# A change to a kernel

A Trainium2 kernel in raw Bass for eight cores. Each change is traced through the code before it is run; then its result is given, and at the end why.

## The inputs

From the reference program:

~~~python
D_MODEL = 1024
BATCH = 32
SEQ = 2048
DEPTH = 2
HEAD_DIM = 64
A_HEADS = 6
A_KV_HEADS = 2
B_HEADS = 6
B_KV_HEADS = 2
C_HEADS = 4
C_Q_RANK = 256
C_KV_RANK = 128
C_NOPE_DIM = 64
C_ROPE_DIM = 32
C_V_DIM = 64
C_QK_DIM = C_NOPE_DIM + C_ROPE_DIM
D_FF = 2816
GRID_W = 64
Q_BLOCK = 128
WINDOW = 128
NUM_BUCKETS = 32
MAX_DISTANCE = 128
ROPE_THETA = 10000.0
ADA_CHUNKS = 9
EPS = 1e-6
NEG_INF = -1e30
A_Q_W = A_HEADS * HEAD_DIM
A_KV_W = A_KV_HEADS * HEAD_DIM
B_Q_W = B_HEADS * HEAD_DIM
B_KV_W = B_KV_HEADS * HEAD_DIM
IN_SIZES = (A_Q_W, A_KV_W, A_KV_W, B_Q_W, B_KV_W, B_KV_W,
            C_Q_RANK, C_KV_RANK, C_ROPE_DIM, D_MODEL, D_MODEL, D_MODEL)
IN_COLS = (A_Q_W + 2 * A_KV_W + B_Q_W + 2 * B_KV_W
           + C_Q_RANK + C_KV_RANK + C_ROPE_DIM + 3 * D_MODEL)
kernel_name = 'hybrid_gated_mixer_encoder'
def setup_inputs(seed: int = 0) -> dict:
    key = jax.random.key(seed)
    ks = jax.random.split(key, 32)
    L, D = DEPTH, D_MODEL
    def nrm(k, shape, scale):
        return jax.random.normal(k, shape, jnp.float32) * scale
    def gain(k, shape):
        return 1.0 + 0.05 * jax.random.normal(k, shape, jnp.float32)
    return {
        'x': nrm(ks[0], (BATCH, SEQ, D), 1.0),
        'c': nrm(ks[1], (BATCH, D), 1.0),
        'ada_w': nrm(ks[2], (L, D, ADA_CHUNKS * D), 0.5 * D ** -0.5),
        'ada_b': nrm(ks[3], (L, ADA_CHUNKS * D), 0.02),
        'norm_ffn1': gain(ks[4], (L, D)),
        'ffn1_w_gu': nrm(ks[5], (L, D, 2 * D_FF), D ** -0.5),
        'ffn1_w_down': nrm(ks[6], (L, D_FF, D), D_FF ** -0.5),
        'norm_mix': gain(ks[7], (L, D)),
        'w_in': nrm(ks[8], (L, D, IN_COLS), D ** -0.5),
        'a_q_norm': gain(ks[9], (L, HEAD_DIM)),
        'a_k_norm': gain(ks[10], (L, HEAD_DIM)),
        'b_sink': nrm(ks[11], (L, B_HEADS), 1.0),
        'rel_bias': nrm(ks[12], (NUM_BUCKETS, B_HEADS), 0.5),
        'c_q_lat_norm': gain(ks[13], (L, C_Q_RANK)),
        'c_w_q_up': nrm(ks[14], (L, C_Q_RANK, C_HEADS * C_QK_DIM), C_Q_RANK ** -0.5),
        'c_kv_lat_norm': gain(ks[15], (L, C_KV_RANK)),
        'c_w_kv_up': nrm(ks[16], (L, C_KV_RANK, C_HEADS * (C_NOPE_DIM + C_V_DIM)), C_KV_RANK ** -0.5),
        'w_br_a': nrm(ks[17], (L, A_Q_W, D), A_Q_W ** -0.5),
        'w_br_b': nrm(ks[18], (L, B_Q_W, D), B_Q_W ** -0.5),
        'w_br_c': nrm(ks[19], (L, C_HEADS * C_V_DIM, D), (C_HEADS * C_V_DIM) ** -0.5),
        'w_out': nrm(ks[20], (L, D, D), D ** -0.5),
        'norm_ffn2': gain(ks[21], (L, D)),
        'ffn2_w_gu': nrm(ks[22], (L, D, 2 * D_FF), D ** -0.5),
        'ffn2_w_down': nrm(ks[23], (L, D_FF, D), D_FF ** -0.5),
        'final_norm': gain(ks[24], (D,)),
    }
~~~

## The kernel

This version passes the check below. Parts that the changes do not touch are left out, as marked.

~~~python
import collections
import numpy as np
import concourse.bass as bass
import concourse.mybir as mybir
from concourse.bass_utils import run_bass_kernel_spmd
F32 = mybir.dt.float32
BF16 = mybir.dt.bfloat16
AF = mybir.ActivationFunctionType
ALU = mybir.AluOpType
D = 1024
S = 2048
KC = 8
FF = 2816
FC = 22
TT = 512
NT = 4
L = 2
EPS = 1e-6
IN_COLS = 4768
NCORES = 8
class Res:
    __slots__ = ("name", "lw", "rd")
    def __init__(self, name):
        self.name = name
        self.lw = None
        self.rd = {}
class Chan:
    def __init__(self, name):
        self.name = name
        self.n = 0
        self.sem = None
class Prog:
    ENG = ("pe", "act", "dve", "pool", "sp")
    def __init__(self, nc, serialize=False):
        self.nc = nc
        self.ops = []
        self.serialize = serialize
        self.eng = {"pe": nc.tensor, "act": nc.scalar, "dve": nc.vector,
                    "pool": nc.gpsimd, "sp": nc.sync}
        self.chans = []
        self.nact = 0
    def chan(self, name):
        c = Chan(name)
        self.chans.append(c)
        return c
    def op(self, eng, fn, reads=(), writes=(), chan=None):
        idx = len(self.ops)
        if eng == "act":
            self.nact += 1
        deps = set()
        rkey = ("c", id(chan)) if chan is not None else eng
        for r in reads:
            if r.lw is not None:
                deps.add((r.lw, True))
        for w in writes:
            if w.lw is not None:
                pw = self.ops[w.lw]
                if not (chan is not None and pw["chan"] is chan and pw["eng"] == eng):
                    deps.add((w.lw, False))
            for k, i in w.rd.items():
                deps.add((i, False))
        if self.serialize and idx > 0:
            deps.add((idx - 1, True))
        for r in reads:
            r.rd[rkey] = idx
        for w in writes:
            w.lw = idx
            w.rd = {}
        ordn = None
        if chan is not None:
            chan.n += 1
            ordn = chan.n
        self.ops.append(dict(eng=eng, fn=fn, deps=deps, chan=chan, ordn=ordn, sig=False))
        return idx
    def emit(self, final_chans=()):
# ... lines 76 to 89 left out
        sem = {e: nc.alloc_semaphore("s_" + e) for e in ("pe", "act", "dve", "pool")}
        for c in self.chans:
            c.sem = nc.alloc_semaphore("c_" + c.name)
# ... lines 93 to 96 left out
        for i, o in enumerate(ops):
            e = o["eng"]
            E = self.eng[e]
# ... lines 100 to 123 left out
        for c in final_chans:
            nc.sync.wait_ge(c.sem, 16 * c.n)
        self.stats = dict(n_ops=len(ops), n_wait=nwait, cnt=dict(cnt))
        return self.stats
def fm(v):
    v = np.asarray(v, np.float32)
    return np.ascontiguousarray(v.reshape(-1, 128).T)
SM = {}
# ... lines 132 to 140 left out
CF_COLS = 1536
SM_COLS = _o
def pack_smalls(inp):
    sm = np.zeros((128, SM_COLS), np.float32)
    def put(key, arr):
        o, w = SM[key]
        assert arr.shape == (128, w), (key, arr.shape)
        sm[:, o:o + w] = arr
    for l in range(L):
# ... lines 150 to 153 left out
        put(("aqn", l), np.tile(np.asarray(inp["a_q_norm"][l], np.float32), 2).reshape(128, 1))
        put(("akn", l), np.tile(np.asarray(inp["a_k_norm"][l], np.float32), 2).reshape(128, 1))
# ... lines 156 to 162 left out
HD = 64
A_SCALE = HD ** -0.5
C_SCALE = 96 ** -0.5
JOB_W = {"gu": 2048, "dn": 1408, "mg0": 2048, "mg1": 2048, "wo": 2048, "kv1": 2048, "kv2": 2048, "kv3": 1792,
         "q1": 2048, "q2": 2048, "q3": 2048, "q4": 2048, "q5": 768}
JOB_N = {"gu": 2 * FC, "dn": 2 * KC * 2, "mg0": KC, "mg1": KC, "wo": 4, "kv1": 1, "kv2": 1, "kv3": 1,
         "q1": 1, "q2": 1, "q3": 1, "q4": 1, "q5": 1}
NCAST = 4
CAST_AHEAD = 4
class Pool:
    def __init__(self, name, bufs):
        self.free = collections.deque((b, Res("%s%d" % (name, i))) for i, b in enumerate(bufs))
    def alloc(self):
        return self.free.popleft()
    def release(self, item):
        self.free.append(item)
class Ring:
    def __init__(self, prog, name, slots, plan, load):
        self.slots = [(s, Res("%s%d" % (name, i)), prog.chan("%s%d" % (name, i))) for i, s in enumerate(slots)]
        self.plan = plan
        self.log = []
        self.load = load
        self.n = [0, 0]
        self.d = [0, 0]
        self.pair = False
        self.rel = 0
        self.loaded = 0
    def start(self):
        if self.plan:
            for _ in range(min(len(self.slots), len(self.plan))):
                self._next()
    def _next(self):
        if self.loaded < len(self.plan):
            key = self.plan[self.loaded]
            self.load(key, *self.slots[self.loaded % len(self.slots)])
            self.loaded += 1
    def set_pair(self, on):
        if on:
            self.n[1], self.d[1] = self.n[0], self.d[0]
        else:
            assert self.n[0] == self.n[1] and self.d[0] == self.d[1]
        self.pair = on
    def use(self, key, sid=0):
        i = self.n[sid]
        self.n[sid] += 1
        if i == len(self.log):
            self.log.append(key)
        assert self.log[i] == key, (self.log[i], key)
        if self.plan:
            assert self.plan[i] == key and i < self.loaded, (key, i, self.loaded)
        s = self.slots[i % len(self.slots)]
        return s[0], s[1]
    def done(self, sid=0):
        self.d[sid] += 1
        lim = min(self.d) if self.pair else self.d[0]
        while self.rel < lim:
            self.rel += 1
            if self.plan:
                self._next()
class Ctx:
    pass
def build(n_seq=4):
    nc = bass.Bass("TRN2", target_bir_lowering=False)
    D_ = {}
    def din(name, shape):
        D_[name] = nc.dram_tensor(name, shape, F32, kind="ExternalInput").ap()
# ... lines 229 to 235 left out
    WB = {}
    for k, w in JOB_W.items():
        din("w_" + k, [L * JOB_N[k], 128, w])
        WB[k] = nc.dram_tensor("b_" + k, [L * JOB_N[k], 128, w], BF16).ap()
    out_d = nc.dram_tensor("out", [n_seq * NT, 128, KC * TT], F32, kind="ExternalOutput").ap()
    tb_d = nc.dram_tensor("tb_scratch", [6, 512], BF16)
    xs_d = nc.dram_tensor("xs", [2, NT, 128, KC * TT], F32).ap()
    hs_d = nc.dram_tensor("hs", [2, NT, 128, KC * TT], BF16).ap()
    os_d = nc.dram_tensor("os", [2, NT, 128, KC * TT], BF16).ap()
    T = {}
    def sb(name, cols, dt=BF16):
        T[name] = nc.alloc_sbuf_tensor(name + "_sb", [128, cols], dt)
        return T[name]
# ... lines 249 to 267 left out
    MODW = 72 * n_seq
# ... lines 269 to 273 left out
    sb("esink", L * 6, F32)
# ... lines 275 to 283 left out
    banks = [nc.alloc_psum_tensor("bank%d" % i, [128, TT], F32) for i in range(8)]
    plan = None
    for _ in range(2):
        P = Prog(nc)
# ... lines 288 to 290 left out
def program(P, n_seq, D_, WB, T, banks, tb_d, xs_d, hs_d, os_d, out_d, plan):
    MODW = 72 * n_seq
# ... lines 293 to 301 left out
    def issue_cast(key):
        kind, i = key
        ch, cres = cast_ch[cast_state["issued"] % NCAST]
        cast_state["issued"] += 1
        wres[key] = Res("wb")
        P.op("pool", lambda E: E.dma_start(out=WB[kind][i], in_=D_["w_" + kind][i]), reads=[cres, tick], writes=[wres[key], cres], chan=ch)
    def load_job(key, slot, res, ch):
        kind, i = key
        if kind == "ada":
            dst = slot[:, 0:2 * KC * 128].bitcast(F32)
            P.op("sp", lambda E: E.dma_start(out=dst, in_=D_["ada"][i]), writes=[res], chan=ch)
            return
        n = cast_idx[key]
        while cast_state["issued"] < min(n + 1 + CAST_AHEAD, len(cast_order)):
            issue_cast(cast_order[cast_state["issued"]])
        P.op("sp", lambda E: E.dma_start(out=slot[:, 0:JOB_W[kind]], in_=WB[kind][i]), reads=[wres[key]], writes=[res], chan=ch)
# ... lines 318 to 320 left out
    def use(ring, key, sid=0):
        if key[0] != "ada" and key not in cast_seen:
            cast_seen[key] = 1
            new_plan["cast"].append(key)
        if plan and sid == 0 and ring is crng:
            credit[0] += credit[1]
            while credit[0] >= 1.0:
                credit[0] -= 1.0
                if cast_state["issued"] < len(cast_order):
                    issue_cast(cast_order[cast_state["issued"]])
        return ring.use(key, sid)
    PA = Pool("pa", banks[0:5])
    PC = Pool("pc", banks[5:8])
    ct = Pool("ct", [T["ct%d" % i] for i in range(3)])
    at = Pool("at", [T["at%d" % i] for i in range(5)])
    st = Pool("st", [T["st%d" % i] for i in range(6)])
    owner = {}
# ... lines 338 to 341 left out
    def bank(own):
        oth = PC if own is PA else PA
        if solo[0] and (not own.free or len(oth.free) > len(own.free)):
            return oth.alloc()
        return own.alloc()
    def unbank(b):
        owner[id(b[1])].release(b)
    cres = Res("consts")
    mres = Res("mods")
    ebres = Res("EB")
# ... lines 352 to 365 left out
    qCr = [Res("qC%d" % j) for j in range(4)]
    oor = [[Res("oo") for _h in range(2)] for _j in range(KC)]
    xsr = [[[Res("xs%d" % t) for _h in range(2)] for t in range(NT)] for _i in range(2)]
    tabr = [Res("tab%d" % i) for i in range(2)]
# ... lines 370 to 372 left out
    for ci in range(2):
        C = Ctx()
        C.sid = ci
        C.X2 = T["X"][:] if ci == 0 else T["X1"]
        act2 = T["act"][:] if ci == 0 else T["act1"]
        C.X = C.X2.rearrange("p (c t) -> p c t", c=KC)
        C.ACT = act2.rearrange("p (f t) -> p f t", f=FC)
        C.Y2 = act2[:, 0:16 * TT].bitcast(F32)
        C.Y = C.Y2.rearrange("p (c t) -> p c t", c=KC)
        C.xr = [Res("x%d_%d" % (ci, c)) for c in range(KC)]
        C.ar = [Res("act%d_%d" % (ci, f)) for f in range(FC)]
        C.own = PC if ci == 0 else PA
        C.ct = ct if ci == 0 else at
        if ci == 0:
            for f in (17, 19, 21):
# ... lines 388 to 390 left out
        else:
            C.mt = at
        mgv = T["mg"][:].rearrange("p (c t) -> p c t", c=4)
        mgr = [Res("mg%d" % c) for c in range(4)]
# ... lines 395 to 399 left out
        C.oich = P.chan("oin%d" % ci)
        C.O2 = T["Oi"] if ci == 0 else T["Oo"]
        C.O = C.O2[:].rearrange("p (c t) -> p c t", c=KC)
        C.oir = [Res("oi%d_%d" % (ci, c)) for c in range(KC)]
# ... lines 404 to 411 left out
    qC = T["qC"].rearrange("p (c t) -> p c t", c=4)
    Oo = T["Oo"][:].rearrange("p (c t) -> p c t", c=KC)
    smalls, condT, ones, epsb, EB, esink = T["smalls"], T["condT"], T["ones"], T["epsb"], T["EB"], T["esink"]
    RA, BONES = T["cbf"][:, 0:128], T["cbf"][:, 128:256]
    mods = T["mods"]
    tabs = [T["tab%d" % i][:].rearrange("p (a t) -> p a t", a=2) for i in range(2)]
    def smcol(key, c=0, n=1):
        o, _ = SM[key]
        return smalls[:, o + c:o + c + n]
    def pe(fn, ns, reads, writes):
        cost[0] += ns
        tick.lw = P.op("pe", fn, reads=reads, writes=writes)
    NS512 = 216.0
    def init():
        for nm in ("cT", "smalls"):
            P.op("sp", lambda E, nm=nm: E.dma_start(out=T[nm][:], in_=D_[nm]), writes=[cres], chan=constch)
        P.op("dve", lambda E: E.memset(ones[:], 1.0), writes=[cres])
        P.op("dve", lambda E: E.memset(epsb[:], EPS), writes=[cres])
        P.op("act", lambda E: E.activation(out=condT[:], in_=T["cT"][:], func=AF.Silu), reads=[cres], writes=[cres])
    ebst = {}
    kvres = kAr + kBr + [r for h in kCr for r in h] + vABr[0] + vABr[1] + vCr + qAr + qBr + qCr
    def init_a():
        cf = T["Oi"][:, 0:2 * CF_COLS].bitcast(F32)
        cfr = C0.oir
        P.op("sp", lambda E: E.dma_start(out=cf, in_=D_["cf"]), writes=cfr, chan=P.chan("cf"))
        P.op("dve", lambda E: E.tensor_copy(out=RA, in_=cf[:, 0:128]), reads=cfr, writes=[cres])
        P.op("dve", lambda E: E.tensor_copy(out=BONES, in_=cf[:, 256:384]), reads=cfr, writes=[cres])
        jt = at.alloc()
        jrev = jt[0][:, 0:64].bitcast(BF16)
        ebst["jrev"] = (jt, jrev)
        P.op("dve", lambda E: E.tensor_copy(out=jrev, in_=cf[:, 1408:1536]), reads=cfr, writes=[jt[1]])
        for l in range(L):
            P.op("act", lambda E, l=l: E.activation(out=esink[:, l * 6:(l + 1) * 6], in_=smcol(("sink", l), 0, 6), func=AF.Exp),
                 reads=[cres], writes=[cres])
        b = bank(PA)
        pe(lambda E, b=b: E.matmul(b[0][0:6, 0:512], lhsT=smcol(("relb", 0), 0, 6)[0:32, :], rhs=cf[0:32, 384:896], start=True, stop=True),
           0, [cres] + cfr, [b[1]])
        tb = at.alloc()
        P.op("act", lambda E, b=b: E.activation(out=tb[0][0:6, :], in_=b[0][0:6, 0:512], func=AF.Exp), reads=[b[1]], writes=[tb[1]])
        unbank(b)
        tbb = st.alloc()
        P.op("dve", lambda E: E.tensor_tensor(out=tbb[0][0:6, :], in0=tb[0][0:6, :], in1=cf[0:6, 896:1408], op=ALU.mult),
             reads=[tb[1]] + cfr, writes=[tbb[1]])
        at.release(tb)
        ebst["tb"] = Res("tbd")
        P.op("sp", lambda E: E.dma_start(out=tb_d.ap(), in_=tbb[0][0:6, :]), reads=[tbb[1]], writes=[ebst["tb"]], chan=P.chan("ebc"))
        st.release(tbb)
    def init_b():
        ebst["s"] = []
        for h in range(6):
            src = bass.AP(tensor=tb_d, offset=h * 512, ap=[[1, 128], [1, 384]])
            s1 = st.alloc()
            P.op("sp", lambda E, s1=s1, src=src: E.dma_start(out=s1[0][:, 0:384], in_=src), reads=[ebst["tb"]], writes=[s1[1]], chan=P.chan("eb%d" % h))
            ebst["s"].append(s1)
    def init_c():
        jt, jrev = ebst["jrev"]
        for h in range(6):
            s1 = ebst["s"][h]
            b = bank(PA)
            pe(lambda E, b=b, s1=s1: E.matmul(b[0][:, 0:384], lhsT=jrev, rhs=s1[0][:, 0:384], start=True, stop=True),
               0, [s1[1], jt[1]], [b[1]])
            st.release(s1)
            P.op("act", lambda E, b=b, h=h: E.activation(out=EB[:, h * 384:(h + 1) * 384], in_=b[0][:, 0:384], func=AF.Copy),
                 reads=[b[1]], writes=[ebres])
            unbank(b)
        at.release(jt)
    def kv_from_ctx():
        w = C1.xr + C1.ar + kvres
        P.op("dve", lambda E: E.memset(T["kA"][:, 0:2], 0.0), writes=w)
        P.op("pool", lambda E: E.memset(T["vAB"], 1.0), writes=vABr[0] + vABr[1])
        P.op("pool", lambda E: E.memset(T["vC"], 1.0), writes=vCr)
        P.op("dve", lambda E: E.memset(T["kC"], 0.0), writes=[r for h in kCr for r in h])
        P.op("pool", lambda E: E.memset(T["qC"], 0.0), writes=qCr)
    def ctx_from_kv():
        P.op("dve", lambda E: E.memset(T["kA"][:, 0:2], 0.0), writes=C1.xr + C1.ar + C1.oir + kvres + [r for x in oor for r in x])
    def mA(l, m, s, c):
        b = l * MODW + ((3 * m + 1) * 8 + c) * n_seq + s
        return mods[:, b:b + 1]
    def mG(l, m, s, c):
        b = l * MODW + ((3 * m + 2) * 8 + c) * n_seq + s
        return mods[:, b:b + 1]
    def mB(l, m, s, c):
        b = l * MODW + (3 * m * 8 + c) * n_seq + s
        return mods[:, b:b + 1]
    ada_jobs = [(l, m, j) for l in range(L) for m in range(3) for j in range(24)]
    ada_state = dict(n=[0, 0])
    def ada_step(sid=0):
        if ada_state["n"][0] >= len(ada_jobs) and sid == 0 or ada_state["n"][sid] >= len(ada_jobs):
# ... lines 500 to 506 left out
        W = slot[:, 0:2 * KC * 128].bitcast(F32).rearrange("p (k j) -> p k j", k=KC)
        b = bank(PC)
        for k in range(KC):
            pe(lambda E, b=b, W=W, k=k: E.matmul(b[0][:, 0:n_seq], lhsT=W[:, k, :], rhs=condT[:, k * n_seq:(k + 1) * n_seq],
                                                 start=(k == 0), stop=(k == KC - 1)), 0, [res, cres], [b[1]])
        crng.done()
        c0 = l * MODW + (m * 24 + j) * n_seq
        P.op("dve", lambda E: E.tensor_scalar(out=mods[:, c0:c0 + n_seq], in0=b[0][:, 0:n_seq], scalar1=smcol(("adab", l), m * 24 + j), scalar2=None, op0=ALU.add),
             reads=[b[1], cres], writes=[mres])
        unbank(b)
        if j == 23:
# ... lines 518 to 520 left out
            for s in range(n_seq):
                P.op("dve", lambda E, s=s: E.scalar_tensor_tensor(
                    out=mv[:, (3 * m + 1) * 8:(3 * m + 2) * 8, s], in0=mv[:, (3 * m + 1) * 8:(3 * m + 2) * 8, s], scalar=1.0, in1=smcol(gk, 0, KC),
                    op0=ALU.add, op1=ALU.mult), reads=[mres, cres], writes=[mres])
                P.op("dve", lambda E, s=s: E.tensor_scalar(
                    out=mv[:, (3 * m + 2) * 8:(3 * m + 3) * 8, s], in0=mv[:, (3 * m + 2) * 8:(3 * m + 3) * 8, s], scalar1=rw, scalar2=None, op0=ALU.mult),
                    reads=[mres], writes=[mres])
    def load_x(C, src, rd):
        for hf in range(2):
            c0 = hf * 4
            P.op("pool", lambda E, c0=c0: E.dma_start(out=C.X2[:, c0 * TT:(c0 + 4) * TT], in_=src[:, c0 * TT:(c0 + 4) * TT]),
                 reads=rd[hf:hf + 1], writes=C.xr[c0:c0 + 4], chan=C.xlch[hf])
    def store_x(C, par, t):
        for hf in range(2):
            c0 = hf * 4
            P.op("pool", lambda E, c0=c0: E.dma_start(out=xs_d[par, t][:, c0 * TT:(c0 + 4) * TT], in_=C.X2[:, c0 * TT:(c0 + 4) * TT]),
                 reads=C.xr[c0:c0 + 4], writes=[xsr[par][t][hf]], chan=C.xsch[hf])
    def store_h(par, t, h):
        P.op("pool", lambda E: E.dma_start(out=hs_d[par, t], in_=h[2][:]), reads=h[1], writes=[hsr[par][t]], chan=hsch[t % 2])
    def load_h(nm, par, t):
        h = hbuf[nm]
        P.op("sp" if nm == "hB" else "pool", lambda E: E.dma_start(out=h[2][:], in_=hs_d[par, t]), reads=[hsr[par][t]], writes=h[1], chan=hch[nm])
        return h
    def load_o(C, par, t):
        P.op("pool", lambda E: E.dma_start(out=C.O2[:], in_=os_d[par, t]), reads=osr[par][t], writes=C.oir, chan=C.oich)
    def square(C, h, c):
        P.op("act", lambda E: E.activation(out=h[0][:, c, :], in_=C.X[:, c, :], func=AF.Square), reads=[C.xr[c]], writes=[h[1][c]])
    def sum_mm(b, h, c):
        pe(lambda E: E.matmul(b[0][:], lhsT=ones[:], rhs=h[0][:, c, :], start=(c == 0), stop=(c == KC - 1)), NS512, [h[1][c], cres], [b[1]])
    def rstd_of(b, nr, nd, tp):
        r = tp.alloc()
        P.op("act", lambda E: E.activation(out=r[0][0:nr, :], in_=b[0][0:nr, :], func=AF.Ln, bias=epsb[0:nr, :], scale=1.0 / nd),
             reads=[b[1], cres], writes=[r[1]])
        P.op("act", lambda E: E.activation(out=r[0][0:nr, :], in_=r[0][0:nr, :], func=AF.Exp, scale=-0.5), reads=[r[1]], writes=[r[1]])
        return r
    def apply_norm(C, b, l, m, s, h):
# ... lines 557 to 559 left out
        for c in range(KC):
            tf = C.ct.alloc()
            P.op("dve", lambda E, tf=tf, c=c: E.tensor_tensor(out=tf[0][:], in0=C.X[:, c, :], in1=r[0][:], op=ALU.mult),
                 reads=[C.xr[c], r[1]], writes=[tf[1]])
# ... lines 564 to 568 left out
    def norm_from_x(C, l, m, s, h):
        b = bank(C.own)
        for c in range(KC):
            square(C, h, c)
            yield ("b", 600)
        yield ("b", 1000)
        for c in range(KC):
            sum_mm(b, h, c)
        yield from apply_norm(C, b, l, m, s, h)
    def x_update(C, h, dc, b, gl, gm, s):
        P.op("dve", lambda E: E.scalar_tensor_tensor(out=C.X[:, dc, :], in0=b[0][:], scalar=mG(gl, gm, s, dc), in1=C.X[:, dc, :], op0=ALU.mult, op1=ALU.add),
             reads=[b[1], C.xr[dc], mres], writes=[C.xr[dc]])
        square(C, h, dc)
    def ffn(C, l, which, s, h, fill=None):
        m = 0 if which == 0 else 2
        for f in range(FC):
            slot, res = use(crng, ("gu", (l * 2 + which) * FC + f), C.sid)
            W = slot[:].rearrange("p (k g j) -> p k g j", k=KC, g=2)
# ... lines 587 to 610 left out
        for dc in range(KC):
            b = bank(C.own)
            for a in range(2):
                slot, res = use(crng, ("dn", ((l * 2 + which) * KC + dc) * 2 + a), C.sid)
                W = slot[:, 0:1408].rearrange("p (f j) -> p f j", f=11)
# ... lines 616 to 632 left out
    def merge_blocks(C, l, h):
        for dc in range(KC):
# ... lines 635 to 638 left out
            BR = s1[:, 1024:2048].rearrange("p (c j) -> p c j", c=8)
# ... lines 640 to 675 left out
        def __init__(self, C, l, h):
            self.g = merge_blocks(C, l, h)
            self.n = 0
            self.mid = False
        def step(self):
            c0 = cost[0]
            self.mid = next(self.g) != "blk"
            if not self.mid:
                self.n += 1
            return cost[0] - c0
    def whole(F):
        while F is not None and F.mid:
            F.step()
            yield None
    def fill_run(F, ns, lim):
        left = ns
        while F is not None and left > 0 and F.n < min(lim, KC):
            left -= F.step() / 0.72
            yield None
        if left > 200:
            yield ("b", left)
    def filled(gen, F, lim):
        while True:
            try:
                r = next(gen)
            except StopIteration as e:
                return e.value
            if r is not None and r[0] == "raw":
                yield ("b", r[1])
            elif r is not None:
                yield from fill_run(F, r[1], lim)
            else:
                yield None
    def merge_out(C, l, s, h):
        sb_ = bank(C.own)
        yield ("raw", 1500)
        for q in range(4):
            slot, res = use(crng, ("wo", l * 4 + q), C.sid)
            W = slot[:].rearrange("p (c k j) -> p c k j", c=2, k=KC)
# ... lines 715 to 731 left out
    def final_norm(C, b, s, t):
        r = rstd_of(b, 128, D, C.ct)
        unbank(b)
        for c in range(KC):
            P.op("dve", lambda E, c=c: E.scalar_tensor_tensor(out=C.Y[:, c, :], in0=C.X[:, c, :], scalar=smcol(("fin", 0), c), in1=r[0][:], op0=ALU.mult, op1=ALU.mult),
                 reads=[C.xr[c], r[1], cres], writes=[C.ar[2 * c], C.ar[2 * c + 1]])
            yield ("b", 800)
        C.ct.release(r)
        P.op("pool", lambda E: E.dma_start(out=out_d[s * NT + t], in_=C.Y2), reads=C.ar[0:16], chan=C.ych)
    def head(C, s, t, h, fill=None, pre=False, F=None):
        if not pre:
            load_x(C, D_["x"][s * NT + t], [])
        yield from fill_run(F, 12000, 4)
        yield from filled(norm_from_x(C, 0, 0, s, h), F, 4)
        yield from whole(F)
        b = yield from filled(ffn(C, 0, 0, s, h, fill), F, KC)
        yield from filled(apply_norm(C, b, 0, 1, s, h), F, KC)
        store_x(C, s % 2, t)
        store_h(s % 2, t, h)
    def heads(s, fill):
        for t in range(NT):
            yield from head(C0, s, t, hbuf["hC%d" % (t % 2)], fill)
    def chain(C, s, l, t, h, F=None, nxt=None):
        par = s % 2
        if F is None:
            F = Filler(C, l, h)
# ... lines 758 to 760 left out
        G = nxt() if nxt else None
# ... lines 762 to 781 left out
    def begin(s, l, t):
        assert plan is None or osn.get((s, l, t)) == 2
        h = load_h("hC%d" % (t % 2), s % 2, t)
        load_o(C0, s % 2, t)
        return Filler(C0, l, h)
    def chains(s, l, after):
        par = s % 2
        if carry[0] is None:
            F = begin(s, l, 0)
            yield ("b", 8000)
        else:
            F = carry[0]
        for t in range(NT):
            load_x(C0, xs_d[par, t], xsr[par][t])
            nx = (s, l, t + 1) if t + 1 < NT else after and (after[0], after[1], 0)
            F = yield from chain(C0, s, l, t, hbuf["hC%d" % (t % 2)], F, nx and (lambda nx=nx: begin(*nx)))
        carry[0] = F
    def chain_one(C, s, l, t):
        par = s % 2
        h = load_h("hC%d" % C.sid, par, t)
        load_o(C, par, t)
        load_x(C, xs_d[par, t], xsr[par][t])
        yield ("b", 8000)
        yield from chain(C, s, l, t, h)
    tabst = dict(i=0)
    def load_tab(which, tt):
        i = tabst["i"]
        tabst["i"] = 1 - i
        P.op("sp", lambda E: E.dma_start(out=T["tab%d" % i][:], in_=D_[which][tt]), writes=[tabr[i]], chan=tabch[i])
        return tabs[i], tabr[i]
# ... lines 812 to 826 left out
    def proj_mm(b, M, W, res, tt):
        for k in range(KC):
            pe(lambda E, k=k: E.matmul(b[0][0:M, :], lhsT=W[:, k, :], rhs=HB[:, k, :], start=(k == 0), stop=(k == KC - 1)),
               NS512, [res, HBr[k]], [b[1]])
    def qk_item(W, res, tt, dst, dres, gain, tab, done=None):
        b = bank(PA)
        proj_mm(b, 128, W, res, tt)
# ... lines 834 to 848 left out
        yield ("b", 1500)
        rope(q, 128, tab, [(slice(0, 128), dst, dres)])
        st.release(q)
    def rope(q, nr, tab, outs):
        tb, tbr = tab()
        b3 = bank(PA)
        pe(lambda E: E.matmul(b3[0][0:nr, :], lhsT=RA[0:nr, 0:nr], rhs=q[0][0:nr, :], start=True, stop=True), NS512, [q[1], cres], [b3[1]])
        t1, t2 = at.alloc(), at.alloc()
        P.op("dve", lambda E: E.tensor_tensor(out=t1[0][0:nr, :], in0=q[0][0:nr, :], in1=tb[0:nr, 0, :], op=ALU.mult), reads=[q[1], tbr], writes=[t1[1]])
        P.op("dve", lambda E: E.tensor_tensor(out=t2[0][0:nr, :], in0=b3[0][0:nr, :], in1=tb[0:nr, 1, :], op=ALU.mult), reads=[b3[1], tbr], writes=[t2[1]])
        unbank(b3)
        for (sl, dst, dres) in outs:
            P.op("dve", lambda E, sl=sl, dst=dst: E.tensor_tensor(out=dst, in0=t1[0][sl, :], in1=t2[0][sl, :], op=ALU.add),
                 reads=[t1[1], t2[1]], writes=[dres])
        at.release(t1)
        at.release(t2)
    def copy_item(W, res, tt, dst, dres, done=None):
        b = bank(PA)
        proj_mm(b, 128, W, res, tt)
        if done:
            done()
        P.op("act", lambda E: E.activation(out=dst, in_=b[0][:], func=AF.Copy), reads=[b[1]], writes=[dres])
        unbank(b)
        yield None
    evn = [0]
    def vevict(dst, b, wr):
        src = b[0][:, 0:256].rearrange("p (m h j) -> p m h j", m=2, h=2)
        for m in range(2):
            P.op("dve", lambda E, m=m: E.tensor_copy(out=dst[:, m], in_=src[:, m]), reads=[b[1]], writes=[wr[m]])
    def vview(v, i):
        return v[:, :, i, :].rearrange("p m (x j) -> p m x j", j=64)[:, :, 0:3:2, :]
    def v_item(W, res, i):
        b = bank(PA)
        o = (i % 4) * 128
        for k in range(KC):
            pe(lambda E, k=k: E.matmul(b[0][:, 0:256], lhsT=HB[:, k, o:o + 128], rhs=W[:, k, :], start=(k == 0), stop=(k == KC - 1)),
               NS512 / 2, [res, HBr[k]], [b[1]])
        vevict(vview(vAB, i), b, [vABr[0][i], vABr[1][i]])
        unbank(b)
        yield None
    def ckv_item(l, slot, res, tt, tab):
        W = slot[:, 0:1280].rearrange("p (k j) -> p k j", k=KC)
        bl = bank(PA)
        proj_mm(bl, 128, W[:, :, 0:128], res, tt)
        sq = st.alloc()
        P.op("act", lambda E: E.activation(out=sq[0][:], in_=bl[0][:], func=AF.Square), reads=[bl[1]], writes=[sq[1]])
        br = bank(PA)
        proj_mm(br, 32, W[:, :, 128:160], res, tt)
        kr = st.alloc()
        P.op("act", lambda E: E.activation(out=kr[0][0:32, :], in_=br[0][0:32, :], func=AF.Copy), reads=[br[1]], writes=[kr[1]])
        unbank(br)
        yield None
        b2 = bank(PA)
        pe(lambda E: E.matmul(b2[0][:], lhsT=ones[:], rhs=sq[0][:], start=True, stop=True), NS512, [sq[1], cres], [b2[1]])
        st.release(sq)
        r = rstd_of(b2, 128, 128, at)
        unbank(b2)
        kvn = st.alloc()
        P.op("dve", lambda E: E.scalar_tensor_tensor(out=kvn[0][:], in0=bl[0][:], scalar=smcol(("ckvn", l)), in1=r[0][:], op0=ALU.mult, op1=ALU.mult),
             reads=[bl[1], r[1], cres], writes=[kvn[1]])
        at.release(r)
        unbank(bl)
        sl = slice(tt * TT, (tt + 1) * TT)
# ... lines 912 to 914 left out
        for p in range(2):
            b = bank(PA)
            pe(lambda E, b=b, p=p: E.matmul(b[0][:], lhsT=slot[:, 1280 + p * 128:1280 + (p + 1) * 128], rhs=kvn[0][:], start=True, stop=True),
               NS512, [res, kvn[1]], [b[1]])
            P.op("act", lambda E, b=b, p=p: E.activation(out=kC[0:64, 2 * p, sl], in_=b[0][0:64, :], func=AF.Copy), reads=[b[1]], writes=[kCr[2 * p][tt]])
            P.op("dve", lambda E, b=b, p=p: E.tensor_copy(out=kC[0:64, 2 * p + 1, sl], in_=b[0][64:128, :]), reads=[b[1]], writes=[kCr[2 * p + 1][tt]])
            unbank(b)
# ... lines 922 to 930 left out
    def lazy_tab(which, tt):
        c = []
        def get():
            if not c:
                c.append(load_tab(which, tt))
            return c[0]
        return get
    def load_item(par, tt, first):
        load_h("hB", par, tt)
        yield ("b", 14000 if first else 12000)
    def kv(s, l):
        par = s % 2
        s1, r1 = use(prng, ("kv1", l))
        s2, r2 = use(prng, ("kv2", l))
        s3, r3 = use(prng, ("kv3", l))
        W1 = s1[:].rearrange("p (k j) -> p k j", k=KC)
        W2 = s2[:].rearrange("p (k j) -> p k j", k=KC)
        items = []
        for tt in range(NT):
            sl = slice(tt * TT, (tt + 1) * TT)
            ta, tc = lazy_tab("ropeA", tt), lazy_tab("ropeC", tt)
            items.append(load_item(par, tt, tt == 0))
            items.append(ckv_item(l, s3, r3, tt, tc))
            items.append(qk_item(W1[:, :, 0:128], r1, tt, kA[:, sl], kAr[tt], smcol(("akn", l)), ta))
            items.append(copy_item(W1[:, :, 128:256], r1, tt, kB[:, sl], kBr[tt]))
            for i in range(4):
                items.append(v_item(W2, r2, tt * 4 + i))
        yield from rr_run(items, 3)
        for _ in range(3):
            prng.done()
    def onorm(ob, sink, outs):
        c = [at.alloc(), at.alloc()]
        for h in range(2):
            P.op("dve", lambda E, h=h: E.tensor_copy(out=c[h][0][:], in_=ob[h][0][:]), reads=[ob[h][1]], writes=[c[h][1]])
            unbank(ob[h])
        def fin():
            tf = at.alloc()
            for h in range(2):
                d = 64 if h == 0 else 0
                kw = {} if sink is None else dict(bias=sink(h, d), scale=1.0)
                P.op("act", lambda E, h=h, d=d, kw=kw: E.activation(out=tf[0][d:d + 64, :], in_=c[h][0][d:d + 64, :], func=AF.Ln, **kw),
                     reads=[c[h][1], cres], writes=[tf[1]])
            P.op("act", lambda E: E.activation(out=tf[0][:], in_=tf[0][:], func=AF.Exp, scale=-1.0), reads=[tf[1]], writes=[tf[1]])
            for h in range(2):
                d = 64 if h == 0 else 0
                o = 64 - d
                dst, dres = outs[h]
                P.op("dve", lambda E, h=h, d=d, o=o, dst=dst: E.tensor_tensor(out=dst, in0=c[h][0][o:o + 64, :], in1=tf[0][d:d + 64, :], op=ALU.mult),
                     reads=[c[h][1], tf[1]], writes=[dres])
            for x in c:
                at.release(x)
            at.release(tf)
        return fin
    def vsel(v, m, i, h):
        return v[:, m, i, h * 64:h * 64 + 128]
    def dense(groups, scale, pair):
        ng = len(groups)
        seq = [(g, kc) for g in range(ng) for kc in range(16)]
        pend = []
        late = []
        obs = {}
        def emit_S(g, kc):
            out = []
            for h in range(2):
                q, qr, k, kr, v, vr, dst = groups[g][h]
                b = bank(PA)
                pe(lambda E, b=b, k=k, q=q, kc=kc: E.matmul(b[0][:], lhsT=k(kc), rhs=q, start=True, stop=True), NS512 / 2 if pair else NS512,
                   [kr(kc), qr], [b[1]])
                out.append(b)
            ps = []
            for h in range(2):
                p = st.alloc()
                b = out[h]
                P.op("act", lambda E, b=b, p=p: E.activation(out=p[0][:], in_=b[0][:], func=AF.Exp, scale=scale), reads=[b[1]], writes=[p[1]])
                unbank(b)
                ps.append(p)
            return ps
        def emit_PV(g, kc, ps):
            if kc == 0:
                obs[g] = [bank(PA), bank(PA)]
            for h in range(2):
                q, qr, k, kr, v, vr, dst = groups[g][h]
                ob = obs[g][h]
                p = ps[h]
                pe(lambda E, ob=ob, p=p, v=v, kc=kc: E.matmul(ob[0][:], lhsT=v(kc), rhs=p[0][:], start=(kc == 0), stop=(kc == 15)),
                   NS512, [vr(kc), p[1]], [ob[1]])
                st.release(p)
            if kc == 15:
                late.append(onorm(obs.pop(g), None, [groups[g][h][6] for h in range(2)]))
        for (g, kc) in seq:
            pend.append((g, kc, emit_S(g, kc)))
            yield None
            if late:
                late.pop(0)()
            if len(pend) > 1:
                emit_PV(*pend.pop(0))
                yield None
        while pend:
            emit_PV(*pend.pop(0))
            yield None
        while late:
            late.pop(0)()
    def window(l, tt):
        kcs = [kc for kc in range(4 * tt - 1, 4 * tt + 5) if 0 <= kc < 16]
        seq = [(j, kc) for j in range(3) for kc in kcs]
        pend = []
        late = []
        obs = {}
        def emit_S(j, kc):
            qb0 = max(kc - 1, 4 * tt)
            qb1 = min(kc + 1, 4 * tt + 3)
            n = (qb1 - qb0 + 1) * 128
            c0 = (qb0 - 4 * tt) * 128
            e0 = (qb0 - (kc - 1)) * 128
            bs = []
            for h in range(2):
                b = bank(PA)
                pe(lambda E, b=b, h=h: E.matmul(b[0][:, 0:n], lhsT=kB[h * 64:(h + 1) * 64, kc * 128:(kc + 1) * 128], rhs=qB[h * 64:(h + 1) * 64, j, c0:c0 + n],
                                                start=True, stop=True), n / 4.8, [kBr[kc // 4], qBr[j]], [b[1]])
                bs.append(b)
            ps = []
            for h in range(2):
                b = bs[h]
                f = at.alloc()
                p = st.alloc()
                e = (j + 3 * h) * 384 + e0
                P.op("act", lambda E, b=b, f=f: E.activation(out=f[0][:, 0:n], in_=b[0][:, 0:n], func=AF.Exp, scale=A_SCALE), reads=[b[1]], writes=[f[1]])
                P.op("dve", lambda E, f=f, p=p, e=e: E.tensor_tensor(out=p[0][:, 0:n], in0=f[0][:, 0:n], in1=EB[:, e:e + n], op=ALU.mult),
                     reads=[f[1], ebres], writes=[p[1]])
                unbank(b)
                at.release(f)
                ps.append(p)
            return (ps, c0, n)
        def emit_PV(j, kc, info):
            ps, c0, n = info
            first, last = kc == kcs[0], kc == kcs[-1]
            if first:
                obs[j] = [bank(PA), bank(PA)]
            for h in range(2):
                ob = obs[j][h]
                p = ps[h]
                pe(lambda E, ob=ob, p=p, h=h: E.matmul(ob[0][:, c0:c0 + n], lhsT=vsel(vAB, 1, kc, h), rhs=p[0][:, 0:n], start=first, stop=last, skip_group_check=True),
                   n / 2.4, [vABr[1][kc], p[1]], [ob[1]])
                st.release(p)
            if last:
                def sink(h, d):
                    o = l * 6 + j + 3 * h
                    return esink[d:d + 64, o:o + 1]
                late.append(onorm(obs.pop(j), sink, [(Oo[h * 64:(h + 1) * 64, 3 + j, :], oor[3 + j][h]) for h in range(2)]))
        for (j, kc) in seq:
            pend.append((j, kc, emit_S(j, kc)))
            yield None
            if late:
                late.pop(0)()
            if len(pend) > 2:
                emit_PV(*pend.pop(0))
                yield None
        while pend:
            emit_PV(*pend.pop(0))
            yield None
        while late:
            late.pop(0)()
    def cq_item(l, W4, r4, tt, tab, done4):
        bl = []
        sqs = []
        for c in range(2):
            b = bank(PA)
            proj_mm(b, 128, W4[:, c], r4, tt)
            sq = st.alloc()
            P.op("act", lambda E, b=b, sq=sq: E.activation(out=sq[0][:], in_=b[0][:], func=AF.Square), reads=[b[1]], writes=[sq[1]])
            bl.append(b)
            sqs.append(sq)
        done4()
        yield None
        b2 = bank(PA)
        for c in range(2):
            pe(lambda E, c=c: E.matmul(b2[0][:], lhsT=ones[:], rhs=sqs[c][0][:], start=(c == 0), stop=(c == 1)), NS512, [sqs[c][1], cres], [b2[1]])
            st.release(sqs[c])
        r = rstd_of(b2, 128, 256, at)
        unbank(b2)
        qn = []
        for c in range(2):
            q = st.alloc()
            P.op("dve", lambda E, c=c, q=q: E.scalar_tensor_tensor(out=q[0][:], in0=bl[c][0][:], scalar=smcol(("cqn", l), c), in1=r[0][:], op0=ALU.mult, op1=ALU.mult),
                 reads=[bl[c][1], r[1], cres], writes=[q[1]])
            unbank(bl[c])
            qn.append(q)
        at.release(r)
        yield None
        s5, r5 = use(prng, ("q5", l))
        W5 = s5[:, 0:768].rearrange("p (c j) -> p c j", c=2)
        def up(o):
            b = bank(PA)
            for c in range(2):
                pe(lambda E, c=c: E.matmul(b[0][:], lhsT=W5[:, c, o:o + 128], rhs=qn[c][0][:], start=(c == 0), stop=(c == 1)), NS512, [r5, qn[c][1]], [b[1]])
            return b
        b = up(256)
        kr = st.alloc()
        P.op("act", lambda E, b=b: E.activation(out=kr[0][:], in_=b[0][:], func=AF.Copy), reads=[b[1]], writes=[kr[1]])
        unbank(b)
        for p in range(2):
            b = up(p * 128)
            P.op("act", lambda E, b=b, p=p: E.activation(out=qC[0:64, 2 * p, :], in_=b[0][0:64, :], func=AF.Copy), reads=[b[1]], writes=[qCr[2 * p]])
            P.op("dve", lambda E, b=b, p=p: E.tensor_copy(out=qC[0:64, 2 * p + 1, :], in_=b[0][64:128, :]), reads=[b[1]], writes=[qCr[2 * p + 1]])
            unbank(b)
# ... lines 1136 to 1141 left out
    def attn(s, l, tt, tabs2):
# ... lines 1143 to 1146 left out
        def chunk(key, c):
            if key not in lazy:
                sl_, rr_ = use(prng, (key, l))
                lazy[key] = (sl_[:].rearrange("p (c k j) -> p c k j", c=2, k=KC), rr_)
            return lazy[key]
        def q_item(j):
            V, rr_ = chunk("q%d" % (j // 2 + 1), j % 2)
            done = prng.done if j % 2 else None
            if j < 3:
                yield from qk_item(V[:, j % 2], rr_, tt, qA[:, j, :], qAr[j], gain, ta, done)
            else:
                yield from copy_item(V[:, j % 2], rr_, tt, qB[:, j - 3, :], qBr[j - 3], done)
        def c_item():
            V, rr_ = chunk("q4", 0)
            yield from cq_item(l, V, rr_, tt, tc, prng.done)
# ... lines 1162 to 1168 left out
        def mk(j, h):
            return (qA[h * 64:(h + 1) * 64, j, :], qAr[j], lambda kc: kA[h * 64:(h + 1) * 64, kc * 128:(kc + 1) * 128], lambda kc: kAr[kc // 4],
                    lambda kc: vsel(vAB, 0, kc, h), lambda kc: vABr[0][kc], (Oo[h * 64:(h + 1) * 64, j, :], oor[j][h]))
        yield from dense([[mk(j, 0), mk(j, 1)] for j in range(3)], A_SCALE, True)
        yield from window(l, tt)
        P.op("sp", lambda E: E.dma_start(out=os_d[par, tt][:, 0:6 * TT], in_=T["Oo"][:, 0:6 * TT]), reads=[r for j in range(6) for r in oor[j]],
             writes=[osr[par][tt][0]], chan=osch)
        osn[(s, l, tt)] = 1
        def mkc(p, h):
            return (qC[:, 2 * p + h, :], qCr[2 * p + h], lambda kc: kC[:, 2 * p + h, kc * 128:(kc + 1) * 128], lambda kc: kCr[2 * p + h][kc // 4],
                    lambda kc: vsel(vC, p, kc, h), lambda kc: vCr[kc], (Oo[h * 64:(h + 1) * 64, 6 + p, :], oor[6 + p][h]))
        yield from dense([[mkc(p, 0), mkc(p, 1)] for p in range(2)], C_SCALE, False)
        P.op("sp", lambda E: E.dma_start(out=os_d[par, tt][:, 6 * TT:8 * TT], in_=T["Oo"][:, 6 * TT:8 * TT]), reads=[r for j in range(6, 8) for r in oor[j]],
             writes=[osr[par][tt][1]], chan=osch2)
        osn[(s, l, tt)] += 1
        return nxt
    osch2 = P.chan("ost2")
    def attns(s, l):
        yield from kv(s, l)
        load_h("hB", s % 2, 0)
        nxt = (lazy_tab("ropeA", 0), lazy_tab("ropeC", 0))
        nxt[0]()
        nxt[1]()
        yield ("b", 6000)
        for tt in range(NT):
            nxt = yield from attn(s, l, tt, nxt)
    def drain(g):
        solo[0] = True
        for _ in g:
            pass
    widx = [0]
    def measure(gens):
        tot = []
        for g in gens:
            c0 = cost[0]
            drain(g)
            tot.append(cost[0] - c0)
        new_plan["weave"].append(tot)
    class Stream:
        def __init__(self, g):
            self.g = g
            self.pe = 0.0
            self.wall = 0.0
            self.alive = True
        def step(self):
            c0, a0 = cost[0], P.nact
            try:
                r = next(self.g)
            except StopIteration:
                self.alive = False
                r = None
            d = cost[0] - c0
            self.pe += d
            self.wall += max(d, 600.0 * (P.nact - a0))
            return r
# ... lines 1224 to 1261 left out
    def half_fill(sid=0):
        fstate[sid] += 1
        if fstate[sid] % 2 == 0:
            ada_step(sid)
# ... lines 1266 to 1270 left out
    for _ in range(24):
# ... lines 1272 to 1285 left out
        two = [x for x in (s, s + 1) if x < n_seq]
        order += [(x, l) for l in range(L) for x in two]
    prev = None
    for n, (s, l) in enumerate(order):
        if prev is None:
            A = heads(1, half_fill) if n_seq > 1 else None
        else:
            A = chains(*prev, (s, l) if n + 1 < len(order) else None)
# ... lines 1294 to 1311 left out
_CACHE = {}
_CONSTS = {}
# ... lines 1314 to 1321 left out
        def angles(pos, dim):
            inv = theta ** (-jnp.arange(0, dim, 2, dtype=jnp.float32) / dim)
            ang = pos.astype(jnp.float32)[:, None] * inv[None, :]
            return np.asarray(jnp.cos(ang)), np.asarray(jnp.sin(ang))
# ... lines 1326 to 1370 left out
    _CONSTS.update(cf=cf, ropeA=ropeA, ropeC=ropeC)
# ... lines 1372 to 1375 left out
    def kp(w):
        return w.reshape(KC, 128, w.shape[-1]).transpose(1, 0, 2)
    def put(key, arrs, w):
        out["w_" + key] = np.ascontiguousarray(np.stack([a.reshape(128, w) for a in arrs]))
# ... lines 1380 to 1404 left out
        def qchunk(base, j):
            return np.concatenate([win[:, :, base + h * 64:base + (h + 1) * 64] for h in (j, j + 3)], axis=2).reshape(128, 1024)
# ... lines 1407 to 1435 left out
def kernel(**inp):
    B = inp["x"].shape[0]
    n_seq = B // NCORES
    if "nc" not in _CACHE:
        _CACHE["nc"] = build(n_seq=n_seq)[0]
    nc = _CACHE["nc"]
    in_maps = make_in_maps(inp, n_seq, NCORES)
    res = run_bass_kernel_spmd(nc, in_maps, core_ids=list(range(NCORES)))
    out = np.stack([r["out"].reshape(n_seq, NT, 128, KC, TT).transpose(0, 1, 4, 3, 2).reshape(n_seq, S, D) for r in res.results])
    return out.reshape(B, S, D).astype(np.float32)
~~~

## The check

Each version is built for the chip and then run in the instruction-level simulator with its race detector on. The run must end, and the outputs must be finite and agree with the reference within bounds. A version can fail by a data race, a semaphore race, a deadlock, NaN or inf, wrong values, a read of memory that it has not written, or a refusal by the build. The simulator fills memory that was never written with NaN and refuses most reads of bytes that still belong to an earlier tile.

## Change 1, to the kernel above

~~~diff
--- before.py
+++ after.py
@@ -443,6 +443,8 @@
         for l in range(L):
             P.op("act", lambda E, l=l: E.activation(out=esink[:, l * 6:(l + 1) * 6], in_=smcol(("sink", l), 0, 6), func=AF.Exp),
                  reads=[cres], writes=[cres])
+            P.op("dve", lambda E, l=l: E.memset(esink[0:64, l * 6:l * 6 + 3], 0.0), reads=[cres], writes=[cres])
+            P.op("dve", lambda E, l=l: E.memset(esink[64:128, l * 6 + 3:l * 6 + 6], 0.0), reads=[cres], writes=[cres])
         b = bank(PA)
         pe(lambda E, b=b: E.matmul(b[0][0:6, 0:512], lhsT=smcol(("relb", 0), 0, 6)[0:32, :], rhs=cf[0:32, 384:896], start=True, stop=True),
            0, [cres] + cfr, [b[1]])
@@ -961,26 +963,30 @@
     def onorm(ob, sink, outs):
         c = [at.alloc(), at.alloc()]
         for h in range(2):
-            P.op("dve", lambda E, h=h: E.tensor_copy(out=c[h][0][:], in_=ob[h][0][:]), reads=[ob[h][1]], writes=[c[h][1]])
+            if sink is None:
+                P.op("dve", lambda E, h=h: E.tensor_copy(out=c[h][0][:], in_=ob[h][0][:]), reads=[ob[h][1]], writes=[c[h][1]])
+            else:
+                P.op("dve", lambda E, h=h: E.tensor_scalar(out=c[h][0][:], in0=ob[h][0][:], scalar1=sink(h), scalar2=None, op0=ALU.add),
+                     reads=[ob[h][1], cres], writes=[c[h][1]])
             unbank(ob[h])
-        def fin():
-            tf = at.alloc()
-            for h in range(2):
-                d = 64 if h == 0 else 0
-                kw = {} if sink is None else dict(bias=sink(h, d), scale=1.0)
-                P.op("act", lambda E, h=h, d=d, kw=kw: E.activation(out=tf[0][d:d + 64, :], in_=c[h][0][d:d + 64, :], func=AF.Ln, **kw),
-                     reads=[c[h][1], cres], writes=[tf[1]])
-            P.op("act", lambda E: E.activation(out=tf[0][:], in_=tf[0][:], func=AF.Exp, scale=-1.0), reads=[tf[1]], writes=[tf[1]])
-            for h in range(2):
-                d = 64 if h == 0 else 0
-                o = 64 - d
-                dst, dres = outs[h]
-                P.op("dve", lambda E, h=h, d=d, o=o, dst=dst: E.tensor_tensor(out=dst, in0=c[h][0][o:o + 64, :], in1=tf[0][d:d + 64, :], op=ALU.mult),
-                     reads=[c[h][1], tf[1]], writes=[dres])
-            for x in c:
-                at.release(x)
-            at.release(tf)
-        return fin
+        tf = at.alloc()
+        todo = []
+        def recip(h, k):
+            d = 64 if h == 0 else 0
+            P.op("dve", lambda E: E.reciprocal(out=tf[0][64 - d:128 - d, k * 256:(k + 1) * 256], in_=c[h][0][d:d + 64, k * 256:(k + 1) * 256]),
+                 reads=[c[h][1]], writes=[tf[1]])
+        def mul(h):
+            d = 64 if h == 0 else 0
+            o = 64 - d
+            dst, dres = outs[h]
+            P.op("dve", lambda E: E.tensor_tensor(out=dst, in0=c[h][0][o:o + 64, :], in1=tf[0][o:o + 64, :], op=ALU.mult),
+                 reads=[c[h][1], tf[1]], writes=[dres])
+            at.release(c[h])
+            if h == 1:
+                at.release(tf)
+        for h in range(2):
+            todo += [lambda h=h: recip(h, 0), lambda h=h: recip(h, 1), lambda h=h: mul(h)]
+        return todo
     def vsel(v, m, i, h):
         return v[:, m, i, h * 64:h * 64 + 128]
     def dense(groups, scale, pair):
@@ -1016,7 +1022,7 @@
                    NS512, [vr(kc), p[1]], [ob[1]])
                 st.release(p)
             if kc == 15:
-                late.append(onorm(obs.pop(g), None, [groups[g][h][6] for h in range(2)]))
+                late.extend(onorm(obs.pop(g), None, [groups[g][h][6] for h in range(2)]))
         for (g, kc) in seq:
             pend.append((g, kc, emit_S(g, kc)))
             yield None
@@ -1073,15 +1079,16 @@
                    n / 2.4, [vABr[1][kc], p[1]], [ob[1]])
                 st.release(p)
             if last:
-                def sink(h, d):
+                def sink(h):
                     o = l * 6 + j + 3 * h
-                    return esink[d:d + 64, o:o + 1]
-                late.append(onorm(obs.pop(j), sink, [(Oo[h * 64:(h + 1) * 64, 3 + j, :], oor[3 + j][h]) for h in range(2)]))
+                    return esink[:, o:o + 1]
+                late.extend(onorm(obs.pop(j), sink, [(Oo[h * 64:(h + 1) * 64, 3 + j, :], oor[3 + j][h]) for h in range(2)]))
         for (j, kc) in seq:
             pend.append((j, kc, emit_S(j, kc)))
             yield None
-            if late:
-                late.pop(0)()
+            for _ in range(2):
+                if late:
+                    late.pop(0)()
             if len(pend) > 2:
                 emit_PV(*pend.pop(0))
                 yield None
~~~

### Trace

**Step 1. The hunks.**
- H1, `init_a`: two DVE memsets per layer zero `esink[0:64, l*6:l*6+3]` and `esink[64:128, l*6+3:l*6+6]`, tracked by `cres`.
- H2a, `onorm`: with a sink, the PSUM evacuation becomes `tensor_scalar` add with pointer `sink(h)`. Touches `c[h]` (pool `at`) and `ob[h]` (PA banks).
- H2b, `onorm`: `tf = at.alloc()` moves out of `fin` to call time. Ln/Exp on ACT are replaced by DVE `reciprocal` in 256-column halves, `mul` reads `tf[o:o+64]`, and six closures are returned.
- H3, `dense`: `late.extend`, with still one pop per step.
- H4, `window`: `sink(h)` covers all 128 partitions, `late.extend`, two pops per step.

**Step 2. H1 and H2a, does the sink land only on the denominator?** The old code took Ln of `c[h][0][d:d + 64]` with `d = 64 if h == 0 else 0`. Head h=0 therefore has its denominator on partitions 64:128 and its numerator on 0:64, and h=1 has the reverse. The column is `o = l * 6 + j + 3 * h`.
- h=0 uses columns l*6+0..2, zeroed on 0:64, the numerator rows.
- h=1 uses columns l*6+3..5, zeroed on 64:128, again the numerator rows.

The numerator gets +0 and the denominator gets +exp(sink), as before. The memsets read and write `cres` after the ACT Exp that writes `cres`, so `P.op` records a dependency on that Exp. `esink` is F32 and fully written by the Exp. The `tensor_scalar` has one PSUM tensor input and an SBUF pointer, the form `ada_step` prints with `smcol(("adab", l), ...)`. The Trainium skill, "PSUM — Partial Sum Buffer", allows VectorE one PSUM tensor input and does not count pointer scalars. The values match.

**Step 3. H2b, the reciprocal and its coverage.** For h=0, `recip` reads `c[0][64:128]` and writes `tf[0:64]`. For h=1 it reads `c[1][0:64]` and writes `tf[64:128]`. With k=0,1 the columns 0:256 and 256:512 are both written before `mul(h)`. `mul` reads `c[h][o:o+64]` and `tf[o:o+64]`, with o=0 for h=0 and o=64 for h=1. Both SBUF inputs now share a start quadrant. A single-input DVE op that shifts partitions also appears at `tensor_copy(out=kC[0:64, ...], in_=b[0][64:128, :])`. `at` tiles are fp32, since `init_a` bitcasts 64 columns into 128 BF16. The denominators are sums of exponentials, so they are positive. The read of `tf[1]` by `mul` depends on the last `recip`. How `emit` turns same-engine dependencies into waits is in left-out lines. No fault shows in the printed lines.

**Step 4. H2b, how many `at` tiles does `onorm` hold?** The pool is `at = Pool("at", [T["at%d" % i] for i in range(5)])`, and `alloc` is `self.free.popleft()`, which raises on an empty deque. Before the change, `onorm` held two tiles until the next pop, where `fin` took `tf` and released all three. Now it takes three at once. `c[0]` returns at closure 3, and `c[1]` and `tf` at closure 6. Two calls with no pop between them need six tiles.

**Step 5. H3, `dense` for group A (3 groups, 48 steps).** PV trails S by one step, through `if len(pend) > 1`.
- PV(0,15) is emitted at step index 16, and `at` goes from 5 free to 2.
- Steps 17 to 22 pop the six closures, back to 5 free.
- PV(1,15) at index 32 allocates, and steps 33 to 38 drain it.
- PV(2,15) comes in `while pend`, followed by `while late`.

`emit_S` in `dense` takes only `st` tiles. The peak is 3 for both the A and C calls, and the pool is whole on return.

**Step 6. H4, `window` at tt=0.** Here `kcs` = [0,1,2,3,4], so there are 5 per j and 15 steps. PV trails by two steps. `emit_S` takes `f`, releases it, then repeats, so it needs one tile at a time.
- Index 6: PV(0,4) is last, `onorm` takes 3, and 2 are free.
- Index 7: `f` is taken and returned, then recip(0,0) and recip(0,1) are popped.
- Index 8: mul(0) and recip(1,0) are popped, 3 free.
- Index 9: recip(1,1) and mul(1) are popped, 5 free.
- Index 11: PV(1,4) triggers `onorm`, 2 free, and indices 12, 13, 14 drain it to 5.
- `while pend` emits PV(2,3) and PV(2,4), `onorm` takes 3, and `while late` drains it.

The j=1 closures finish exactly at the last loop step, before the tail needs three tiles. With one pop per step, `c[1]` and `tf` would still be held, leaving 3 free. The printed two pops leave all 5.

**Step 7. Middle and last tiles.** For tt=1 and tt=2, `kcs` has 6 entries and 18 steps. `onorm` falls at index 7, drains at 8 to 10, falls at index 13, drains at 14 to 16, and the tail is clean. For tt=3, `kcs` = [11..15], the same as tt=0. The lowest free count is 2, and 1 while `f` is out.

**Step 8. Does another stream hold `at` tiles meanwhile?** The woven stream is `heads` or `chains`, both on `C0`, whose `C.ct` is `ct`. `C.ct = at` and `C.mt = at` apply to `ci == 1`. `ctx_from_kv` shows that C1's memory aliases the kv buffers, so C1 is not live during attention. C0's `mt` is set in left-out lines 388 to 390, in the branch opposite `C.mt = at`. `jt` is released at the end of `init_c`, which writes `EB`, read by `window`. `weave` is left out. Even one extra held tile would leave `f` a slot, and the printed lines show no other holder.

**Step 9. PSUM and tile reuse.** `unbank(ob[h])` stays right after the evacuation, so bank lifetimes are unchanged. Only DVE reads `ob`, after the PE writes, through `ob[h][1]`. When `c[0]` is released after mul(0) and reused as `f`, the ACT Exp write depends on `w.rd["dve"]`, the index of mul(0). That is the last DVE reader.

**Step 10. Are `Oo` writes recorded before their store?** Both `dense` and `window` end with `while late`, so every `mul` is recorded on `oor` before the SP store that reads it. The next tile's `mul` writes depend on that store's channel read. The removed ACT ops touched only `c`, `tf` and `cres`, so no other buffer leaned on their waits. They change only `P.nact`, and with it the weave balance. Every dependency points to an earlier op index, so no wait cycle can form.

**Step 11. Forecast.** The sink arithmetic is preserved, all of `tf` is written before it is read, and `at` never runs out. The riskiest new accesses are the three-tile hold in `window`, closed by `for _ in range(2):`, and the full-partition sink add, closed by the two memsets. The remaining risk lies in the unprinted weave. This version should pass.

Verdict before the run: it passes the check (chance of passing: 82 in 100).

### Result

The version passed the check.

## Why change 1 passed

A near version failed with a data race:

~~~text
RaceCondition: Serialization hazard (Vector (DVE) instruction with SBUF inputs in different quadrants then Vector (DVE) read through the second SBUF read interface): the earlier instruction is DVE instruction #2353 and engine DVE is only synchronized with DVE instructions through #2350 when the current instruction issues; the earlier instruction's two SBUF tensor inputs start in different quadrants (groups of 32 partitions), the current one has two SBUF tensor inputs or may run in a two-port perf mode (trn2: and reads a quadrant of the earlier one's second input), and the engine does not wait until it is empty before any instruction after the earlier one, the current one included: it can han [cut]
~~~

From that version to this one:

~~~diff
--- before.py
+++ after.py
@@ -974,5 +974,5 @@
         def recip(h, k):
             d = 64 if h == 0 else 0
-            P.op("dve", lambda E: E.reciprocal(out=tf[0][d:d + 64, k * 256:(k + 1) * 256], in_=c[h][0][d:d + 64, k * 256:(k + 1) * 256]),
+            P.op("dve", lambda E: E.reciprocal(out=tf[0][64 - d:128 - d, k * 256:(k + 1) * 256], in_=c[h][0][d:d + 64, k * 256:(k + 1) * 256]),
                  reads=[c[h][1]], writes=[tf[1]])
         def mul(h):
@@ -980,5 +980,5 @@
             o = 64 - d
             dst, dres = outs[h]
-            P.op("dve", lambda E: E.tensor_tensor(out=dst, in0=c[h][0][o:o + 64, :], in1=tf[0][d:d + 64, :], op=ALU.mult),
+            P.op("dve", lambda E: E.tensor_tensor(out=dst, in0=c[h][0][o:o + 64, :], in1=tf[0][o:o + 64, :], op=ALU.mult),
                  reads=[c[h][1], tf[1]], writes=[dres])
             at.release(c[h])
~~~

The deciding rule is in the Trainium skill, "VectorE: DVE Perf Modes", and the message agrees with it. A DVE instruction whose two SBUF inputs start in different quadrants can hang with a later DVE read through the second interface of a shared quadrant, unless a wait, drain or held instruction intervenes.

The near version's `mul` read `c[h][0][o:o + 64, :]` with `tf[0][d:d + 64, :]`, 64 partitions apart. The original `fin` has that line, but issued both multiplies back to back. The h=1 multiply has an input off quadrant 0 and is held; it leaves the SBUF read quadrant at partition 64, so a follower starting at partition 0 is held too.

Split into closures, `mul(0)` is no longer followed back to back by the held h=1 multiply: in `dense`, with one pop per step, DVE ops of the woven stream can be issued between `mul(0)` and `recip(1, 0)`. #2353 is likely a `mul(0)`. The later instruction is likely a full-partition multiply from the woven stream, overlapping `tf[64:128]`.

The passing version writes the reciprocal to `tf[0][64 - d:128 - d, ...]` and reads `tf[0][o:o + 64, :]`. Both inputs of `mul` start on the same partition, so it is no longer the hazardous earlier instruction. The shift moves into the one-input `reciprocal`; its behaviour on a chip is not run.

The trace in hindsight. Step 3 held the deciding fact, "Both SBUF inputs now share a start quadrant", but never tied it to the hang rule, and step 11 ranked other risks first.

Step 6 is false in "With one pop per step, `c[1]` and `tf` would still be held, leaving 3 free" at the tail. With one pop, indices 7 to 11 run five closures, `onorm` at index 11 takes the last 3 tiles, and `emit_S` at index 12 finds 0 free (not run).

Step 3 closed the partition shift on similar passing code and left `emit` unseen. Step 8 rested on left-out `mt` and `weave` lines; the pass shows that no `alloc` found `at` empty.

To carry over. When a change splits or re-spaces DVE work in raw Bass, compare the start quadrants of both SBUF inputs of each two-input op. Where they differ, check whether a wait or a held instruction still comes before the next DVE read through the second interface.
